# A change to a kernel

A Trainium2 kernel in Tile. Each change is traced through the code before it is run; then its result is given, and at the end why.

## The inputs

From the reference program:

~~~python
D_MODEL = 1024
BATCH = 1
SEQ = 1024
DEPTH = 1
MEM_LEN = 256
NORM_EPS = 1e-6
MLA_HEADS = 8
MLA_NOPE_DIM = 64
MLA_ROPE_DIM = 32
MLA_QK_DIM = MLA_NOPE_DIM + MLA_ROPE_DIM
MLA_V_DIM = 64
MLA_Q_RANK = 192
MLA_KV_RANK = 128
ROPE_BASE = 10000.0
Q_BLOCK = 128
HG_HEADS = 4
HG_KEY_DIM = 128
HG_VAL_DIM = 128
HG_CHUNK = 64
MLA_WIDTH = MLA_HEADS * MLA_V_DIM
HG_FWIDTH = HG_HEADS * HG_KEY_DIM
HG_WIDTH = HG_HEADS * HG_VAL_DIM
MIX_WIDTH = MLA_WIDTH + HG_WIDTH
IN_SIZES = (MLA_Q_RANK, MLA_KV_RANK, MLA_ROPE_DIM, HG_FWIDTH, HG_FWIDTH, HG_FWIDTH, HG_WIDTH, HG_WIDTH)
IN_WIDTH = sum(IN_SIZES)
X_HEADS = 4
X_HEAD_DIM = D_MODEL // X_HEADS
MOE_GROUPS = 8
MOE_PER_GROUP = 8
MOE_EXPERTS = MOE_GROUPS * MOE_PER_GROUP
MOE_TOP_K = 2
MOE_HIDDEN = 256
MOE_BLOCK = 128
_first_inputs = first_inputs
SSM_GROUP = 16
SSM_WIDTH = D_MODEL // 2
SSM_GROUPS = SSM_WIDTH // SSM_GROUP
SSM_STATE = 64
CONV_WIDTH = D_MODEL
CONV_K = 3
D_FF = 4 * D_MODEL
DT_MIN = 1e-3
DT_MAX = 1e-1
def setup_inputs(seed=0):
    out = dict(first_inputs(seed))
    for name, value in second_inputs(seed + 1).items():
        if name != "x":
            out[name + "_2"] = value
    return out
def setup_inputs(seed=0):
    import zlib
    import numpy as np
    out = dict(_drawn_inputs(seed))
    spreads = {}
    factors = {'norm_ffn': 8.0,
     'moe_w_group': 3.831,
     'moe_b_group': 8.0,
     'moe_w_expert': 4.103,
     'moe_b_expert': 8.0,
     'moe_w_gate': 3.809,
     'moe_w_up': 3.583,
     'moe_w_down': 3.585,
     'norm_mix_g_2': 59.373,
     'b_in_2': 59.419,
     'lam_re_2': 64.0,
     'lam_im_2': 64.0,
     'log_dt_2': 64.0,
     'ssm_b_re_2': 64.0,
     'ssm_b_im_2': 64.0,
     'ssm_c_re_2': 64.0,
     'ssm_c_im_2': 64.0,
     'ssm_d_2': 200.0,
     'w_glu_a_2': 3.276,
     'w_glu_b_2': 23.905,
     'conv_b_2': 200.0,
     'norm_mlp_g_2': 200.0,
     'norm_final_g_2': 22.885}
    for name, (base, spread) in spreads.items():
        noise = np.random.default_rng([zlib.crc32(name.encode()), seed]).standard_normal(out[name].shape)
        drawn = base * np.exp(spread * noise) if base else spread * noise
        out[name] = jnp.asarray(drawn.astype(out[name].dtype))
    for name, factor in factors.items():
        out[name] = (out[name] * factor).astype(out[name].dtype)
    return out
~~~

## The kernel

This version passes the check below. Parts that the changes do not touch are left out, as marked.

~~~python
import math
from functools import partial
from itertools import chain
from contextlib import ExitStack, nullcontext
import numpy as np
import concourse.bass as bass
import concourse.tile as tile
from concourse import mybir
F32 = mybir.dt.float32
F32R = mybir.dt.float32r
I32 = mybir.dt.int32
AF = mybir.ActivationFunctionType
ALU = mybir.AluOpType
AX = mybir.AxisListType
PSUM = bass.MemoryType.PSUM
NOSYNC = mybir.DependencyInfo(mybir.DependencyClass.NoSync, mybir.DependencyReason.DATA)
DRAM = bass.MemoryType.DRAM
T = 1024
D = 1024
# ... lines 20 to 26 left out
def _vec_columns(inp):
    cols, at = [], 0
    def put(name, a):
# ... lines 30 to 34 left out
        cols.append(p.reshape(n, 128).T)
# ... lines 36 to 56 left out
def host_arrays(inp):
# ... lines 58 to 69 left out
    for h in range(4):
        s = slice(h * 128, h * 128 + 128)
# ... lines 72 to 117 left out
    for l in range(6):
        m = 1 << l
        masks.append(((s // (2 * m)) == (t // (2 * m))) & ((s // m) != (t // m)))
# ... lines 121 to 134 left out
    def matmul(self, *a, **k):
        return self._add(self.nc.tensor.matmul, a, k)
    def transpose(self, *a, **k):
        return self._add(self.nc.tensor.transpose, a, k)
class Builder:
# ... lines 140 to 143 left out
        self.T = TensorQueue(nc, tc)
    def pool(self, name, bufs=1, ctx=None, **kw):
# ... lines 146 to 155 left out
    def split(self, hi, lo, src, scale=None, engine=None):
        nc = self.nc
        if scale is None:
            self.last_split = nc.scalar.activation(hi, src, AF.Copy)
            (engine or nc.vector).tensor_sub(lo, src, hi.bitcast(F32))
        else:
            nc.scalar.activation(hi, src, AF.Copy, scale=scale)
# ... lines 163 to 183 left out
    def banks(self, fill=0, **bufs):
# ... lines 185 to 188 left out
        def pool(c, n, b):
            self.pp[n] = c.enter_context(self.tc.tile_pool(name="ps_" + n, bufs=b, space=PSUM, reuse_waits="tile"))
        if fill and not self.pp:
# ... lines 192 to 194 left out
    def psum(self, name="mm"):
        name = self.alias.get(name, name)
        if name == "fill":
            if self.fills is None:
                self.fills, self.nfill = self.pp[name].tile([128, 512], F32, name=name), 0
            self.nfill += 1
            return self.fills[:, self.nfill % 2 * 256:self.nfill % 2 * 256 + 256]
        return self.pp[name].tile([128, 2, 512] if name == "s" else [128, 512], F32, name=name)
# ... lines 203 to 217 left out
    def bcast_rows(self, col, n=NT, out=None):
        nc = self.nc
        for h in range(-(-n // 4)):
            p = self.psum("ax")
            w = min(4, n - 4 * h)
            for j in range(w):
                i = 4 * h + j
                self.T.transpose(p[:, j * 128:(j + 1) * 128], col[:, i:i + 1].to_broadcast([128, 128]), self.ident)
            nc.scalar.activation(out[:, h * 512:h * 512 + w * 128], p[:, :w * 128], AF.Copy)
# ... lines 227 to 237 left out
    def run(self):
# ... lines 239 to 246 left out
        self.pp = {}
# ... lines 248 to 253 left out
        self.ident, self.ones, self.invf = cst[:, :128], cst[:, 128:136], cst[:, 136:152]
# ... lines 255 to 273 left out
        self.hd = self.dp.tile([T, D], F32, name="hd")
        self.cd = self.dp.tile([2 * T, D], F32, name="cd")
        self.banks(mm=3, pv=1, ax=3, s5=1)
# ... lines 277 to 301 left out
    def phase1(self, p1, xp, cx, c1):
        nc, A = self.nc, self.A
        HS = [slice(0, 512), slice(512, 1024)]
        with ExitStack() as ch:
            hp, jp, ip = [self.pool(n, ctx=ch, side="right") for n in ("p1h", "p1j", "p1i")]
            def tile(name, shape=(128, 512), bufs=2, dt=F32):
                p = ip if name in ("tf0", "tf1", "q", "z") else jp if name in ("f0", "f1", "k0", "k1", "gs0", "gs1", "msk") else hp
                return p.tile(list(shape), dt, name=name, bufs=bufs)
# ... lines 310 to 312 left out
            for k in range(8):
                hi = xp.tile([128, T], F32R, name=f"xh{k}")
                lo = xp.tile([128, T], F32R, name=f"xl{k}")
                for hs in range(2):
# ... lines 317 to 319 left out
                    xs.append(x)
                self.xg.append((hi, lo))
# ... lines 322 to 334 left out
            for hs in range(2):
                c = slice(hs * 4, hs * 4 + 4)
                nc.vector.tensor_copy(rcol[:, c], self.rstd_col(self.col_sums([(a[hs], 0, 128) for a in acc], 4), 4, 1.0 / D))
# ... lines 338 to 354 left out
            for h in range(4):
# ... lines 356 to 364 left out
                if h < 3:
# ... lines 366 to 368 left out
                    if h == 2:
                        tails.append(tail)
# ... lines 371 to 394 left out
    def latents(self, p1, tile):
        nc, A = self.nc, self.A
        HS = [slice(0, 512), slice(512, 1024)]
# ... lines 398 to 402 left out
        for b in range(3):
# ... lines 404 to 406 left out
            for hs in range(2):
# ... lines 408 to 416 left out
                c = slice(hs * 4, hs * 4 + 4)
                if b == 1:
# ... lines 419 to 421 left out
                    for i in range(4):
                        self.T.transpose(p[:, i * 32:(i + 1) * 32], z[64:96, i * 128:(i + 1) * 128],
                                            self.ident[64:96, 64:96])
                    nc.scalar.activation(self.kr[:, c], p[:, :128].rearrange("p (i d) -> p i d", d=32), AF.Copy)
# ... lines 426 to 428 left out
                yield
    def gemm_fm(self, wb, xg, half, kk=8, m=128, order=None):
        p = self.psum()
        hs = slice(half * 512, half * 512 + 512)
        self.mm3(p[:m], [((wb[0][:, k, :m], wb[1][:, k, :m]), (xg[k][0][:, hs], xg[k][1][:, hs])) for k in order or range(kk)])
        return p
    def hgrn_in(self, h, tile, into, first=None):
        nc, A = self.nc, self.A
        HS = [slice(0, 512), slice(512, 1024)]
        def pre(b):
            wb = b == 0 and first or self.weight(A["w_h"][h * 5 + b], [128, 8, 128])
            for half in range(2):
# ... lines 441 to 443 left out
                yield half, z
# ... lines 445 to 447 left out
        for d in range(2):
            for half, z in pre(d):
                th = tile("tf%d" % d, bufs=4)
                nc.scalar.activation(th, z, AF.Tanh, scale=0.5)
                tf[d].append(th)
                yield
        for b, dst in ((2, q), (3, None), (4, g)):
            for half, z in pre(b):
                if dst is None:
                    p = self.psum("ax")
                    for j in range(4):
                        self.T.transpose(p[:, j * 128:(j + 1) * 128], z[:, j * 128:(j + 1) * 128], self.ident)
                    nc.scalar.activation(vt[:, half * 4:half * 4 + 4], p.rearrange("p (a b) -> p a b", a=4), AF.Copy)
                else:
# ... lines 462 to 465 left out
                    dst.append(t)
                yield
    def hgrn_head(self, h, cur, lb, og, tile):
        nc = self.nc
        HS = [slice(0, 512), slice(512, 1024)]
# ... lines 471 to 476 left out
        def levels(half):
            f, k = [], []
            for d in range(2):
# ... lines 480 to 483 left out
                f.append(ft)
                k.append(kt)
            ks = tile("th")
            nc.gpsimd.tensor_add(ks, k[0], k[1])
            p = self.psum("ax")
            for j in range(4):
                js = slice(j * 128, (j + 1) * 128)
                self.T.matmul(p[:, js], ks[:, js], q[half][:, js], start=True, stop=True)
            At_ = tile("At", bufs=4)
            At[half] = At_
            nc.vector.tensor_tensor(At_.rearrange("p (a b) -> p a b", a=4), p.rearrange("p (a b) -> p a b", a=4),
                                    self.ident[:, None, :].to_broadcast([128, 4, 128]), op=ALU.mult)
            qd = []
            for d in range(2):
                qt = tile("qd%d" % d) if h < 3 else tile("z") if half else tile("tf%d" % d, bufs=4)
                nc.vector.tensor_mul(qt, q[half], f[d])
                qd.append(qt)
# ... lines 501 to 503 left out
            for l in range(6):
# ... lines 505 to 509 left out
                nc.scalar.activation(vw(qm)[:, :, 1], vw(qd[0])[:, :, 1], AF.Copy)
                nc.scalar.activation(vw(qm)[:, :, 0], vw(qd[1])[:, :, 0], AF.Copy)
                nc.scalar.activation(vw(km)[:, :, 0], vw(kd[0])[:, :, 0], AF.Copy)
                nc.scalar.activation(vw(km)[:, :, 1], vw(kd[1])[:, :, 1], AF.Copy)
                p = self.psum("ax")
                for j in range(4):
                    js = slice(j * 128, (j + 1) * 128)
# ... lines 517 to 530 left out
                yield
            for d in range(2):
# ... lines 533 to 536 left out
                for j in range(4):
                    self.T.transpose(p[:, j * 128:(j + 1) * 128], kd[d][:, j * 128:(j + 1) * 128], self.ident)
                nc.scalar.activation(kt, p.rearrange("p (a b) -> p a b", a=4), AF.Copy)
                for w in range(2):
                    ws = slice(w * 64, w * 64 + 64)
                    p = self.psum("ax")
                    for j in range(4):
                        self.T.matmul(p[:, j * 128:(j + 1) * 128], kt[ws, j], vt[ws, half * 4 + j],
                                         start=True, stop=True)
                    nc.scalar.activation(U[d][:, half * 8 + w:half * 8 + 8:2],
                                         p.rearrange("p (a b) -> p a b", a=4), AF.Copy)
            yield
        def both():
            if h < 3:
                for half in range(2):
                    yield from levels(half)
            else:
                for _ in zip(levels(0), levels(1)):
                    yield
        def tail():
            bank = "ax" if h < 2 else "mm"
            for a in range(14):
# ... lines 559 to 561 left out
                if a % 2:
                    yield
            for half in range(2):
                p = self.psum(bank)
                for j in range(4):
                    js = slice(j * 128, (j + 1) * 128)
                    mm = [(vt[:, half * 4 + j], At[half][:, js], js)]
                    for w in range(2):
                        c = half * 8 + j * 2 + w
                        cs = slice(j * 128 + w * 64, j * 128 + w * 64 + 64)
                        if c > 0:
                            mm.append((U[0][:, c - 1], QD[0][half][:, cs], cs))
                        if c < 15:
                            mm.append((U[1][:, c + 1], QD[1][half][:, cs], cs))
# ... lines 576 to 581 left out
                yield
                ro = self.rstd_col(self.col_sums([(sq, 0, 128)], 4, bank), 4, 0.25 / 128)
                p = self.psum(bank)
                for j in range(4):
                    self.T.transpose(p[:, j * 128:(j + 1) * 128], ro[:, j:j + 1].to_broadcast([128, 128]), self.ident)
# ... lines 587 to 591 left out
                yield
        return both(), tail()
    def sincos(self, pool, ang, n, name):
# ... lines 595 to 597 left out
        for bits in (9, 9, 9):
            e = math.floor(math.log2(rest))
            c = math.floor(rest / 2.0 ** (e - bits + 1)) * 2.0 ** (e - bits + 1)
            parts.append(c)
            rest -= c
        parts.append(rest)
        magic = 1.5 * 2.0 ** 23
        out = []
        for j, quarter in enumerate((0.0, 0.25)):
# ... lines 607 to 618 left out
            out.append(o)
        return out
    def mla_start(self, p1, cx):
# ... lines 622 to 668 left out
        pp = self.pool("mla_p", ctx=cx)
        self.qkv, self.qp = {}, [pp, None]
        def prep(pr):
# ... lines 672 to 675 left out
            w = [pp.tile([128, 640], F32R, name="w" + x, bufs=1) for x in "hl"]
# ... lines 677 to 680 left out
            for i in range(NT):
                ts = slice(i * 128, (i + 1) * 128)
# ... lines 683 to 689 left out
                yield
# ... lines 691 to 695 left out
                nc.scalar.activation(k[:, i, :, 0:64], p[:, 0:128].rearrange("p (h d) -> p h d", h=2), AF.Copy,
                                     scale=self.rkv[:, i:i + 1])
                yield
            ss = self.sm.tile([128, NT, 2], F32, name="ss", bufs=2)
            for i0 in (0, 4):
                t = slice(i0, i0 + 4)
                s3 = pp.tile([128, 4, 2, 96], F32, name="s2", bufs=1)
# ... lines 703 to 712 left out
            for i0 in (0, 4):
                t = slice(i0, i0 + 4)
                s2 = pp.tile([128, 4, 2, 96], F32, name="s2", bufs=1)
                nc.scalar.activation(s2, q[:, t], AF.Square)
                nc.vector.tensor_reduce(ss[:, t], s2, axis=AX.X, op=ALU.add)
            for i0 in (0, 4):
                t = slice(i0, i0 + 4)
                t4 = pp.tile([128, 4, 4, 2, 16], F32, name="s2", bufs=1)
# ... lines 721 to 728 left out
        def values():
            v = self.qkv[0][2] = self.value_tile(0)
            w = self.weight(A["wqkv"][0, :, 320:448], [128, 128])
            for i in range(NT):
                ts = slice(i * 128, (i + 1) * 128)
# ... lines 734 to 736 left out
                if i % 2:
                    yield
        return prep, values, gk, kv
    def mla_phase(self, prep, values, gk, kv):
        nc = self.nc
        HS = [slice(0, 512), slice(512, 1024)]
        with ExitStack() as cx:
# ... lines 744 to 748 left out
            def turn(qk, hh, out):
                for n, src, g in (("k", qk[1], gk), ("q", qk[0], None)):
                    dst = [tp.tile([96, T], F32R, name=n + "T" + x, bufs=2) for x in "hl"]
                    out.append(dst)
                    for i in range(4):
                        p = self.psum("fill")
                        for j in range(2):
                            self.T.transpose(p[:96, j * 128:(j + 1) * 128], src[:, i * 2 + j, hh], self.ident)
                        cs = slice(i * 256, i * 256 + 256)
                        self.split(dst[0][:, cs], dst[1][:, cs], p[:96], g)
                        yield
            def scores(kT, qT, sq, hh, i, sums):
                ts = slice(i * 128, (i + 1) * 128)
# ... lines 762 to 771 left out
            def flip(i, P, st):
# ... lines 773 to 775 left out
                js = slice(i % 2 * 128, i % 2 * 128 + 128)
                for k4 in range(2):
                    p = self.psum("ax")
                    for kk in range(4):
                        self.T.transpose(p[:, kk * 128:(kk + 1) * 128],
                                         P[:, (k4 * 4 + kk) * 128:(k4 * 4 + kk + 1) * 128], self.ident)
# ... lines 782 to 784 left out
            def product(pr, hh, i, PT, v, sums, st):
                rows, other = (slice(0, 64), slice(64, 128)) if hh == 0 else (slice(64, 128), slice(0, 64))
# ... lines 787 to 799 left out
                for j in range(4):
                    self.T.transpose(p[:, j * 128:(j + 1) * 128],
                                        sums[:, 1, j:j + 1].to_broadcast([128, 128]), self.ident)
                rb, t = [lp.tile([128, 512], F32, name="at" + x, bufs=1) for x in "rt"]
                nc.scalar.activation(rb[rows], p[rows], AF.Copy)
                nc.scalar.activation(t[rows], pv[other], AF.Copy)
# ... lines 806 to 808 left out
                nc.scalar.activation(hl[0][rows], t[rows], AF.Copy)
# ... lines 810 to 814 left out
            def between(pr):
                if pr == 0:
                    yield from values()
                if pr < 4:
                    yield from turn(self.qkv[pr], 1, turned[2 * pr + 1])
                    if pr < 3:
                        yield from prep(pr + 1)
                    for _ in kv:
                        yield
                    if pr < 3:
                        while at[0] < self.LAST:
                            yield
                        yield from turn(self.qkv[pr + 1], 0, turned[2 * pr + 2])
# ... lines 828 to 861 left out
    def out_proj(self, gp):
        nc, A = self.nc, self.A
        HS = [slice(0, 512), slice(512, 1024)]
# ... lines 865 to 874 left out
    def residual_gemm(self, rp, wname, mix, old, new, gain, order=range(8)):
        nc, A = self.nc, self.A
        HS = [slice(0, 512), slice(512, 1024)]
# ... lines 878 to 893 left out
    def cross_kv(self, mp):
# ... lines 895 to 899 left out
        def start():
# ... lines 901 to 909 left out
            nc.vector.tensor_copy(rc, self.rstd_col(self.col_sums([(acc, 0, 128)], 2), 2, 1.0 / D))
            nc.vector.tensor_mul(rq, rc, rc)
            nc.vector.tensor_mul(gk, self.v("x_q_norm", 0, 2), self.v("x_k_norm", 0, 2))
        def keys(h):
            kz = []
            for b in (2 * h, 2 * h + 1):
# ... lines 916 to 922 left out
                kz.append((z, sq))
                yield
# ... lines 925 to 929 left out
            for j in range(2):
                self.T.transpose(p[:, j * 128:(j + 1) * 128], rk[:, j:j + 1].to_broadcast([128, 128]), self.ident)
# ... lines 932 to 937 left out
            yield
        def values(h):
            wb = [self.weight(A["xwv"][h, k4], [128, 4, 256], mp if k4 else None) for k4 in range(2)]
            for i in range(2):
                ks = slice(i * 128, (i + 1) * 128)
                p = self.psum()
                self.mm3(p[:, :256],
                         [((mh[:, k, ks], ml[:, k, ks]), (wb[k // 4][0][:, k % 4], wb[k // 4][1][:, k % 4]))
# ... lines 946 to 949 left out
                yield
        def step(h):
            if h < 0:
                start()
                yield
            else:
                yield from keys(h)
                yield from values(h)
        return step
    def cross(self, c3, gp, ch, ce):
        nc, A = self.nc, self.A
        HS = [slice(0, 512), slice(512, 1024)]
        c5, cq = ExitStack(), ExitStack()
        s5 = self.s5_prep(self.pool("s5p", ctx=c5))
        kp = self.pool("xkv", ctx=cq)
        r1 = kp.tile([128, 3, NT], F32, name="r1")
        nc.vector.tensor_copy(r1[:, 0], self.rstd_col(self.col_sums([(self.acc1, 0, 128)]), NT, 1.0 / D))
# ... lines 967 to 971 left out
        def queries(h):
# ... lines 973 to 977 left out
            for j in range(2):
# ... lines 979 to 989 left out
                q.append((qh, ql))
# ... lines 991 to 995 left out
        def attend(h, q, t, xk, xv, o):
            for half in range(2):
                PT = [[qp.tile([128, 512], F32R, name=f"xPT{b}{x}", bufs=2) for x in "hl"] for b in range(2)]
                for j2 in range(2):
# ... lines 1000 to 1002 left out
                    for jj in range(2):
                        i = half * 4 + j2 * 2 + jj
                        ts = slice(i * 128, (i + 1) * 128)
# ... lines 1006 to 1017 left out
                    for b in range(2):
                        for jj in range(2):
                            self.T.transpose(pt[:, b * 256 + jj * 128:b * 256 + jj * 128 + 128],
                                                P[:, jj, b * 128:(b + 1) * 128], self.ident)
# ... lines 1022 to 1024 left out
                for j in range(2):
                    p = self.psum("pv")
                    cs = slice(j * 128, j * 128 + 128)
# ... lines 1028 to 1048 left out
        s5()
# ... lines 1050 to 1064 left out
        def after(m, g):
# ... lines 1066 to 1068 left out
            for hs in range(2):
                p = self.psum(("pv", "mm")[hs])
                for i in range(4):
                    c = (4 * hs + i) * 128
                    self.T.transpose(p[:, i * 128:(i + 1) * 128], g[:, c:c + 128], self.ident)
                nc.scalar.activation(row[:, 4 * hs:4 * hs + 4].rearrange("p i q -> p (i q)"), p, AF.Copy)
            nc.sync.dma_start(self.hd.rearrange("(i p) c -> p i c", p=128)[:, :, m * 128:(m + 1) * 128], row)
        last = None
        for m in range(8):
# ... lines 1078 to 1090 left out
            for hs in range(2):
# ... lines 1092 to 1096 left out
                nc.scalar.activation(g[:, HS[hs]], xh, AF.Copy, scale=self.v("norm_ffn", m))
# ... lines 1098 to 1108 left out
        nc.vector.tensor_copy(r2, self.rstd_col(self.col_sums([(acc, 0, 128)]), NT, 1.0 / D))
        lt = hp.tile([128, T], F32, name="hg", bufs=2)[:72]
        for hs in range(2):
            nc.scalar.activation(lt[:, HS[hs]], pl[hs][:72], AF.Copy)
        cr.close()
        self.eraw.append((self.pool("moe_w1", ctx=ce, side="right"), 4))
        self.expert_loads(4)
        return lt, r2
    def route(self, hp, mp, lt, r2):
# ... lines 1118 to 1123 left out
        for h in range(2):
            p = self.psum()
            for j in range(4):
                i = 4 * h + j
                self.T.transpose(p[:, j * 72:(j + 1) * 72], lt[:, i * 128:(i + 1) * 128], self.ident[:72, :72])
# ... lines 1129 to 1133 left out
        def tile(name, shape):
            return hp.tile([128] + list(shape), F32, name=name, bufs=1)
# ... lines 1136 to 1181 left out
        before = tile("before", (GROUPS, 2 * NT))
# ... lines 1183 to 1191 left out
        V.tensor_tensor(before, before, ohf, op=ALU.mult)
        V.tensor_reduce(rank, before.rearrange("p e i -> p i e"), axis=AX.X, op=ALU.add)
        for j, w in enumerate((w1, w2)):
            js = slice(j * NT, j * NT + NT)
# ... lines 1196 to 1201 left out
        def table(k, n):
# ... lines 1203 to 1207 left out
            p = self.psum("s5" if k else "pv")[:, :n * GROUPS]
# ... lines 1209 to 1211 left out
        def rows():
            for j in range(2):
                js = slice(j * NT, j * NT + NT)
# ... lines 1215 to 1220 left out
    def left_over(self, hp, mp, scan, ohf, before, rank, vals):
# ... lines 1222 to 1224 left out
        def tile(name, shape):
            return hp.tile([128] + list(shape), F32, name=name, bufs=1)
# ... lines 1227 to 1232 left out
        blk = tile("blk", (2, 2 * NT))
        over = mp.tile([128, 2, 2 * NT], F32, name="over")
        V.tensor_reduce(over[:, 0], before.rearrange("p e i -> p i e"), axis=AX.X, op=ALU.add)
        self.floor128(blk[:, 0], rank, 0.0)
        V.tensor_scalar(blk[:, 1], rank, 127.5, -1000.0, op0=ALU.is_lt, op1=ALU.mult)
        V.scalar_tensor_tensor(blk[:, 1], blk[:, 0], -1.0, blk[:, 1], op0=ALU.add, op1=ALU.add)
        V.tensor_add(over[:, 0], over[:, 0], blk[:, 1])
        V.scalar_tensor_tensor(over[:, 1], blk[:, 0], -128.0, rank, op0=ALU.mult, op1=ALU.add)
        pt = self.psum("ax")
        self.T.transpose(pt[:GROUPS, :128], inc, self.ident)
# ... lines 1243 to 1287 left out
    def expert_loads(self, n):
        for _ in range(n):
            part = next(self.parts, None)
            if part:
                (g, m), i = MEMBERS[part[0]], part[1]
                self.raws.append(self.expert_load(g + GROUPS * m, i))
# ... lines 1294 to 1326 left out
    def expert_rows(self, X, h, x):
        p = self.psum("ax")
        for k in range(4):
            c = (4 * h + k) * 128
            self.T.transpose(p[:, k * 128:(k + 1) * 128], X[:, c:c + 128], self.ident)
# ... lines 1332 to 1351 left out
    def expert_turn(self, hid, t):
        p = self.psum("ax")
        for k in range(2):
            self.T.transpose(p[:, k * 128:(k + 1) * 128], hid[:, k], self.ident)
        self.split(*[x.rearrange("p k s -> p (k s)") for x in t], p[:, :256])
        return t
    def expert_down(self, ps, t, w, first, last):
        for m in range(2):
            ns = slice(m * 512, m * 512 + 512)
# ... lines 1361 to 1364 left out
    def expert_out(self, y, ps, sidx, wslot):
        nc = self.nc
        y = y.rearrange("p (a b) -> p a b", a=2)
        nc.scalar.activation(y[:, 0], ps[:, 0], AF.Copy, scale=wslot)
        nc.vector.tensor_scalar(y[:, 1], ps[:, 1], wslot, None, op0=ALU.mult)
        nc.gpsimd.indirect_dma_start(out=self.cd, out_offset=bass.IndirectOffsetOnAxis(ap=sidx, axis=0),
                                     in_=y.rearrange("p a b -> p (a b)"), in_offset=None,
                                     bounds_check=2 * T - 1, oob_is_err=False)
    def experts(self):
        nc, tc = self.nc, self.tc
        with ExitStack() as cx:
# ... lines 1376 to 1378 left out
            X = [self.wp.tile([128, D], F32, name="wraw", bufs=1)]
            x1, et = self.expert_tiles(ep, 1), self.turn_tiles(ep)
            X += [ep.tile([128, D], F32, name=f"X{i}") for i in range(1, 4)]
            nc.scalar.activation(X[0], w[0][1][:, 1].bitcast(F32), AF.Copy, scale=0.0)
# ... lines 1383 to 1385 left out
            for i in range(3):
                zero = x[i % 2][0].bitcast(F32).rearrange("p k s -> p (k s)")[:, None, :].to_broadcast([128, 2, 512])
                nc.vector.tensor_scalar(X[1 + i].rearrange("p (a b) -> p a b", a=2), zero, 0.0, None, op0=ALU.mult)
            nxt, hid, ps, n = None, None, None, len(MEMBERS)
            for c, (g, m) in enumerate(MEMBERS + [(GROUPS, 0)]):
                t = []
                def turn():
                    t.extend(self.expert_turn(hid, et if c == 1 else self.turn_tiles(ep)))
                def rows():
                    nxt.append(self.expert_rows(X[1 + g % 3], 0, self.expert_tiles(ep, 0)))
                if c < n:
                    if c:
                        self.expert_loads(len(self.raws) < 2 and 2 - len(self.raws))
                        with tc.issue_after(rows_done.ins) if c == 1 else nullcontext():
                            w = [self.expert_split(ep, self.raws.pop(0)) for _ in range(2)]
                    if m == 0:
                        x = nxt or x
                        if g + 1 < GROUPS:
                            self.gather(X[1 + g % 3], gidx[:, g + 1:g + 2])
                    nxt = []
                    ahead = c + 1 < n and MEMBERS[c + 1][1] == 0
                    up = self.expert_up(ep, x, w, rslot[:, g:g + 1], mslot[:, m, g:g + 1], [turn] * (c > 0) + [rows] * ahead)
                else:
                    turn()
                if c:
                    gp, mp = MEMBERS[c - 1]
                    last = c == n or MEMBERS[c][1] == 0
                    if mp == 0:
                        ps = self.psum("s")
                    self.expert_loads(not self.raws)
                    self.expert_down(ps, t, self.expert_split(ep, self.raws.pop(0)), mp == 0, last)
                    if last:
                        self.expert_out(X[1 + (gp - 1) % 3 if gp else 0], ps, sidx[:, gp:gp + 1], wslot[:, gp:gp + 1])
                if nxt:
                    nxt.append(self.expert_rows(X[1 + g % 3], 1, self.expert_tiles(ep, 1)))
                hid = up
            over, vals, ovx = self.over
            blocks = nc.values_load(ovx[0:1, 3 * OVER:], min_val=0, max_val=OVER,
                                    skip_runtime_bounds_check_because="2048 rows leave at most 15 blocks over")
            with tc.For_i(0, blocks) as i:
                to = [x[:, 0:1] if x.shape[1] == GROUPS else x[:, :, 0:1] for x in self.slots]
                ro = [x.rearrange("p (i s) -> p i s", i=NT) for x in X[1:3]]
                sg = ep.tile([128, 256], F32, name="esg")
                hid = ep.tile([128, 2, 128], F32, name="ehid")
                bo = sg[:, 0:2 * NT * (NV + 1)].rearrange("p (c k) -> p c k", k=NV + 1)
                nc.vector.tensor_scalar(bo[:, :, NV], over[:, 0], 0.0, None, op0=ALU.is_equal)
                nc.vector.tensor_tensor(bo[:, :, 0:NV], vals, bo[:, :, NV:].to_broadcast([128, 2 * NT, NV]), op=ALU.mult)
                nc.vector.tensor_scalar(over[:, 0], over[:, 0], -1.0, None, op0=ALU.add)
                one, tok, count = X[1][:, 0:128], X[1][:, 128:256], hid[:, 0]
                nc.vector.tensor_scalar(one, self.ident, 0.0, 1.0, op0=ALU.mult, op1=ALU.add)
                nc.vector.tensor_scalar(tok, self.ident, vals[:, 0, 0:1], None, op0=ALU.mult)
                p = self.psum()
                self.T.matmul(p[:, :128], one, tok, start=True, stop=True)
                nc.vector.tensor_scalar(count, p[:, :128], -1.0, None, op0=ALU.add)
                p = self.psum()
                for j in range(2):
                    self.rows(ro[j], count, over[:, 1, j * NT:j * NT + NT])
                for c in range(2 * NT):
                    self.T.matmul(p[:, :NV], ro[c // NT][:, c % NT], bo[:, c, 0:NV], start=c == 0, stop=c == 2 * NT - 1)
                self.fill_rows(to, hid[:, 1, 0:NV + 4, None], p[:, 0:1])
                self.fill_slots(to, hid[:, 1, 0:NV + 4, None], p[:, 1:NV])
                self.gather(X[1], to[0])
                x = [self.expert_rows(X[1], h, self.expert_tiles(ep, h)) for h in range(2)]
                ps = self.psum("s")
                for m in range(3):
                    e = nc.values_load(ovx[0:1, m * OVER:m * OVER + OVER][:, bass.ds(i, 1)], engines=[mybir.EngineType.SP],
                                       min_val=0, max_val=63,
                                       skip_runtime_bounds_check_because="clamped when the table is made")
                    w = [self.expert_split(ep, self.expert_load(e, j)) for j in range(3)]
                    hid = self.expert_up(ep, x, w[:2], to[3], to[4][:, m])
                    self.expert_down(ps, self.expert_turn(hid, self.turn_tiles(ep)), w[2], m == 0, m == 2)
                self.expert_out(X[1], ps, to[1], to[2])
    def combine(self, cx, sink):
        nc = self.nc
        xp = self.pool("combx", side="right", ctx=cx)
        bp = self.pool("comb", ctx=cx)
        for half in range(2):
            xs, ys = [], []
            for m in range(8):
                x = xp.tile([128, 512], F32, name="cx", bufs=12)
# ... lines 1466 to 1481 stand in the diff
    def s5_prep(self, pp):
        nc, A = self.nc, self.A
        V, G = nc.vector, nc.gpsimd
        self.s5w = self.dp.tile([4, 128, 4, 2, 128], F32, name="s5w")
        self.s5y = self.dp.tile([4, 128, 4, 2, 128], F32, name="s5y")
        self.s5e = self.dp.tile([4, 128, 2, 4, 128], F32, name="s5e")
        self.s5k = self.dp.tile([16, 32, 112 + 128], F32, name="s5k")
        self.s5t = self.dp.tile([128, 32, 128], F32, name="s5t")
        self.s5d = self.dp.tile([128, 16], F32, name="s5d")
        def step():
            def tile(name, shape, bufs=1):
                return pp.tile([128] + list(shape), F32, name=name, bufs=bufs)
            par, b, c = tile("par", (3, 16)), tile("b", (2, 16, 16)), tile("c", (2, 16, 16))
            nc.sync.dma_start(par, A["s5p"])
            nc.sync.dma_start(b, A["s5b"])
# ... lines 1497 to 1502 stand in the diff
            t = tile("t", (9, 16))
            dt, mag, ang, den, er, q1, q2, tm, mag8 = [t[:, j] for j in range(9)]
            nc.scalar.activation(dt, par[:, 2], AF.Exp)
            V.tensor_mul(tm, lr, dt)
            nc.scalar.activation(mag, tm, AF.Exp)
            V.tensor_mul(ang, li, dt)
            sin, cos = self.sincos(pp, ang, 16, "s5")
            def cmul(dst, x, y, tmp, e):
                e.tensor_mul(tmp[0], x[1], y[1])
                e.tensor_mul(tmp[1], x[0], y[1])
                e.tensor_mul(tmp[2], x[1], y[0])
                e.tensor_mul(dst[0], x[0], y[0])
                e.tensor_sub(dst[0], dst[0], tmp[0])
                e.tensor_add(dst[1], tmp[1], tmp[2])
            pw = tile("pw", (2, 9, 16))
            ptm = tile("ptm", (3, 4, 16))
            V.memset(pw[:, 0, 0], 1.0)
            V.memset(pw[:, 1, 0], 0.0)
            V.tensor_mul(pw[:, 0, 1], mag, cos)
            V.tensor_mul(pw[:, 1, 1], mag, sin)
            for m in (1, 2, 4):
                cmul([pw[:, r, m + 1:2 * m + 1] for r in range(2)], [pw[:, r, 1:m + 1] for r in range(2)],
                     [pw[:, r, m:m + 1].to_broadcast([128, m, 16]) for r in range(2)],
                     [ptm[:, j, :m] for j in range(3)], V)
            V.tensor_mul(den, lr, lr)
            V.tensor_mul(tm, li, li)
            V.tensor_add(den, den, tm)
            V.reciprocal(den, den)
            V.tensor_scalar(er, pw[:, 0, 1], -1.0, None, op0=ALU.add)
            ei = pw[:, 1, 1]
            V.tensor_mul(q1, er, lr)
            V.tensor_mul(tm, ei, li)
            V.tensor_add(q1, q1, tm)
            V.tensor_mul(q1, q1, den)
            V.tensor_mul(q2, ei, lr)
            V.tensor_mul(tm, er, li)
            V.tensor_sub(q2, q2, tm)
            V.tensor_mul(q2, q2, den)
            ph = tile("ph", (2, 10, 16))
            V.tensor_copy(ph[:, 0, 0], cos)
            V.tensor_copy(ph[:, 1, 0], sin)
            for j in range(9):
                x = [ph[:, r, j] for r in range(2)]
                cmul([ph[:, r, j + 1] for r in range(2)], x, x, [ptm[:, jj, 0] for jj in range(3)], V)
            V.tensor_mul(mag8, mag, mag)
            V.tensor_mul(mag8, mag8, mag8)
            V.tensor_mul(mag8, mag8, mag8)
            nc.gpsimd.dma_start(self.s5d, mag8)
            for blk in range(4):
                Q = slice(blk * 4, blk * 4 + 4)
                e = tile("e", (2, 4, 128))
                G.memset(e[:, 0, :, 0:1], 1.0)
                G.memset(e[:, 1, :, 0:1], 0.0)
                et = tile("et", (3, 4, 64))
                for l in range(7):
                    m = 1 << l
                    cmul([e[:, r, :, m:2 * m] for r in range(2)], [e[:, r, :, 0:m] for r in range(2)],
# ... lines 1560 to 1570 stand in the diff
                    cmul([w1[:, r] for r in range(2)],
                         [pw[:, r, 7::-1, qq:qq + 1].to_broadcast([128, 8, 16]) for r in range(2)],
                         [bb[:, r, None].to_broadcast([128, 8, 16]) for r in range(2)],
                         [tmp[:, j, :8] for j in range(3)], V)
                    p = self.psum("s5")
                    for r in range(2):
                        self.T.transpose(p[:, r * 128:(r + 1) * 128], w1[:, r].rearrange("p j c -> p (j c)"),
                                            self.ident)
                    o = tile("w1t", (256,))
                    nc.scalar.activation(o, p[:, :256], AF.Copy)
                    nc.scalar.dma_start(self.s5w[blk][:, q], o.rearrange("p (r n) -> p r n", r=2))
                    ca = tile("ca", (2, 9, 16), 5)
                    cmul([ca[:, r] for r in range(2)],
                         [pw[:, r, :, qq:qq + 1].to_broadcast([128, 9, 16]) for r in range(2)],
                         [c[:, r, qq, None].to_broadcast([128, 9, 16]) for r in range(2)],
                         [tmp[:, j] for j in range(3)], V)
                    V.tensor_scalar(ca[:, 1], ca[:, 1], -1.0, None, op0=ALU.mult)
# ... lines 1588 to 1603 stand in the diff
    def block2(self):
        nc, A = self.nc, self.A
        HS = [slice(0, 512), slice(512, 1024)]
        self.x3d = self.dp.tile([8, 128, T], F32, name="x3d")
        self.x4d = self.dp.tile([8, 128, T], F32, name="x4d")
        cbd = self.dp.tile([2, 8, 128, T], F32, name="cbd")
        c4 = ExitStack()
        cx = ExitStack()
        xp = self.pool("x3g", ctx=cx)
        xg = [[xp.tile([128, T], F32R, name=f"yh{m}"), xp.tile([128, T], F32R, name=f"yl{m}")] for m in range(8)]
        with ExitStack() as cs:
            sp = self.pool("sink", ctx=cs)
            acc = sp.tile([128, T], F32, name="acc3")
            def sink(m, half, x):
                self.split(xg[m][0][:, HS[half]], xg[m][1][:, HS[half]], x, self.v("norm_mix_g_2", m))
                if m == 0:
                    nc.scalar.activation(acc[:, HS[half]], x, AF.Square)
                else:
                    s = sp.tile([128, 512], F32, name="s3", bufs=2)
                    nc.scalar.activation(s, x, AF.Square)
                    nc.gpsimd.tensor_add(acc[:, HS[half]], acc[:, HS[half]], s)
                nc.scalar.dma_start(self.x3d[m][:, HS[half]], x)
            r3 = xp.tile([128, NT], F32, name="r3")
            rb = xp.tile([128, T], F32, name="rb3")
            for half in self.combine(cs, sink):
                c = slice(half * 4, half * 4 + 4)
                nc.vector.tensor_copy(r3[:, c], self.rstd_col(self.col_sums([(acc[:, HS[half]], 0, 128)], 4), 4, 1.0 / D))
                self.bcast_rows(r3[:, c], 4, out=rb[:, HS[half]])
        self.out("x3", lambda o: [(o.rearrange("(h p) t -> h p t", p=128), self.x3d)])
        cz = ExitStack()
        zp = self.pool("z", ctx=cz)
        z = [[zp.tile([128, T], F32R, name=f"z{x}{b}") for x in "hl"] for b in range(4)]
        with ExitStack() as cs:
            self.s5(self.pool("s5", ctx=cs), xg, rb, z)
            self.conv(self.pool("conv", ctx=cs), xg, rb, cbd)
        self.out("z", lambda o: [(o[b * 128:(b + 1) * 128], z[b][0].bitcast(F32)) for b in range(4)])
        mg = self.pool("mg", side="right", ctx=c4)
        m1 = [mg.tile([128, T], F32, name="mg", bufs=17) for _ in range(8)]
        m2 = [mg.tile([128, T], F32, name="mg", bufs=17) for _ in range(8)]
        with ExitStack() as cs:
            tp = self.pool("gate", ctx=cs)
            for i in range(8):
                w = self.weight(A["wgab"][i], [128, 8, 128])
                wa, wb = [x[:, :4] for x in w], [x[:, 4:] for x in w]
                for hs in range(2):
                    p = self.gemm_fm(wb, z, hs, kk=4)
                    sb = tp.tile([128, 512], F32, name="sb", bufs=2)
                    nc.scalar.activation(sb, p, AF.Sigmoid)
                    p = self.gemm_fm(wa, z, hs, kk=4)
                    nc.vector.tensor_mul(m1[i][:, HS[hs]], p, sb)
                for name, at, dst in (("w2gs", 28, None), ("w2gc", 36, m2[i])):
                    wb = self.weight(A[name][i], [128, 8, 128])
                    for hs in range(2):
                        p = self.gemm_fm(wb, xg, hs)
                        t = tp.tile([128, 512], F32, name="gt", bufs=2)
                        nc.vector.tensor_mul(t, p, rb[:, HS[hs]])
                        if dst is None:
                            nc.scalar.activation(t, t, AF.Sigmoid, bias=self.v("b_in_2", at + i))
                            nc.gpsimd.tensor_mul(m1[i][:, HS[hs]], m1[i][:, HS[hs]], t)
                        else:
                            nc.scalar.activation(dst[:, HS[hs]], t, AF.Sigmoid, bias=self.v("b_in_2", at + i))
        cz.close()
        cx.close()
        cm = ExitStack()
        with ExitStack() as cs:
            cp = self.pool("cb", ctx=cs)
            cb = []
            for m in range(8):
                cb.append([cp.tile([128, T], F32R, name=f"cb{m}{x}") for x in "hl"])
                for x in range(2):
                    nc.sync.dma_start(cb[m][x].bitcast(F32), cbd[x, m])
            mer = []
            for i in range(8):
                wb = self.weight(A["wco"][i], [128, 8, 128])
                ts = []
                for hs in range(2):
                    p = self.gemm_fm(wb, cb, hs)
                    t = cp.tile([128, 512], F32, name="mt", bufs=4)
                    nc.vector.tensor_mul(t, p, m2[i][:, HS[hs]])
                    nc.vector.tensor_add(t, t, m1[i][:, HS[hs]])
                    ts.append(t)
# ... lines 1685 to 1687 left out
                mer.append((h, l))
# ... lines 1689 to 1697 left out
        nc.vector.tensor_copy(r4, self.rstd_col(self.col_sums([(self.acc1, 0, 128)]), NT, 1.0 / D))
# ... lines 1699 to 1704 left out
    def s5(self, sp, xg, rb, z):
        nc, A = self.nc, self.A
        V, G = nc.vector, nc.gpsimd
        ud, yd = [self.dp.tile([4, 8, 128, 128], F32, name=x) for x in ("ud", "yd")]
        def tile(name, shape, bufs=1, dt=F32):
            return sp.tile([128] + list(shape), dt, name=name, bufs=bufs)
# ... lines 1711 to 1713 left out
        for b in range(4):
# ... lines 1715 to 1723 left out
            us.append(u)
        for b in range(4):
# ... lines 1726 to 1751 left out
            G.tensor_add(r_[:, 0], r_[:, 0], t[:, 0])
            G.tensor_sub(r_[:, 1], r_[:, 1], t[:, 1])
# ... lines 1754 to 1760 left out
            G.tensor_mul(t2[:, 0], sc[:, 0], er)
# ... lines 1762 to 1764 left out
            G.tensor_mul(t3[:, 0], sc[:, 0], ei)
# ... lines 1766 to 1768 left out
            for w in range(2):
                ws = slice(w * 64, w * 64 + 64)
                p = self.psum("ax")
                for q in range(4):
                    o = p[:, q * 128:(q + 1) * 128]
                    self.T.matmul(o, TT[:, 2 * q + w], U[:, 2 * q + w], start=True, stop=False)
                    for r in range(2):
                        self.T.matmul(o, w3[ws, q, r], st[ws, r, q, 0:128], start=False, stop=r == 1)
                nc.scalar.activation(Y[:, :, w], p.rearrange("p (q k) -> p q k", q=4), AF.Copy)
# ... lines 1778 to 1783 left out
            nc.scalar.activation(z[b][0].rearrange("p (k i) -> p k i", i=8), nat, AF.Copy)
            V.tensor_sub(z[b][1].rearrange("p (k i) -> p k i", i=8), nat,
                         z[b][0].bitcast(F32).rearrange("p (k i) -> p k i", i=8))
    def conv(self, cp, xg, rb, cbd):
        nc, A = self.nc, self.A
        V = nc.vector
        for i in range(8):
# ... lines 1791 to 1794 left out
            for n, at in (("c", 12), ("v", 20), ("b", 4)):
                wb = self.weight(A["w2" + n][i], [128, 8, 128])
                bias = self.v("b_in_2", at + i)
                for hs in range(2):
                    sl = slice(hs * 512, hs * 512 + 512)
# ... lines 1800 to 1819 left out
    def mlp(self, ap, rb):
        nc, A = self.nc, self.A
        HS = [slice(0, 512), slice(512, 1024)]
        with ExitStack() as cx:
# ... lines 1824 to 1828 left out
            for g in range(8):
                hid = []
                for b in range(4):
# ... lines 1832 to 1839 left out
                    hid.append(hl)
# ... lines 1841 to 1853 left out
            r5 = self.rstd_col(self.col_sums([(acc, 0, 128)]), NT, 1.0 / D)
# ... lines 1855 to 1860 left out
def kernel(**inputs):
# ... lines 1862 to 1867 left out
    O = {"y": nc.dram_tensor("y_dram", (D, T), F32, kind="ExternalOutput").ap()}
# ... lines 1869 to 1873 left out
~~~

## The check

Each version is built for the chip and then run in the instruction-level simulator with its race detector on. The run must end, and the outputs must be finite and agree with the reference within bounds. A version can fail by a data race, a semaphore race, a deadlock, NaN or inf, wrong values, a read of memory that it has not written, or a refusal by the build. The simulator fills memory that was never written with NaN and refuses most reads of bytes that still belong to an earlier tile. Tile gives a tile its slot at its first write; tiles of one tag take their slots in the order in which the code first writes them, while other ready work may be reordered; a deadlock over slots is found when the kernel is built. The race detector takes semaphore waits and drains, with what follows from them, as order. Queue order serves between TensorE's matmuls and transposes, except in the row-tile case below; on another engine it does not order a compute instruction's write after an earlier compute instruction's read, whatever the distance. It also counts as data races, when nothing orders them, two engines on one PSUM bank and 32-partition quadrant, reads included; two matmuls from different row tiles of one tiling mode into one bank and quadrant; and two Pool instructions in which different Q7 cores both read or both write the same 16 partitions, the cores being counted from each operand's start partition. A wait on an engine's compute instruction covers its earlier compute instructions. Most reads of SBUF or PSUM bytes last written under another tensor's name are refused, padding included.

## Change 1, to the kernel above

~~~diff
--- before.py
+++ after.py
@@ -1466,16 +1466,15 @@
                 nc.scalar.dma_start(x, self.x2d[m][:, half * 512:half * 512 + 512])
                 xs.append(x)
             for i in range(half * 4, half * 4 + 4):
+                y = [bp.tile([128, D], F32, name="cy", bufs=10) for c in range(2)]
                 for c in range(2):
-                    y = bp.tile([128, D], F32, name="cy", bufs=10)
-                    nc.sync.dma_start(y, self.cd[c * T + i * 128:c * T + (i + 1) * 128])
-                    ys.append(y)
+                    nc.sync.dma_start(y[c], self.cd[c * T + i * 128:c * T + (i + 1) * 128])
+                (nc.gpsimd if i % 2 else nc.vector).tensor_add(y[0], y[0], y[1])
+                ys.append(y[0])
             for m in range(8):
                 p = self.psum("ax")
                 for j in range(4):
-                    for c in range(2):
-                        self.T.matmul(p[:, j * 128:(j + 1) * 128], ys[2 * j + c][:, m * 128:(m + 1) * 128],
-                                         self.ident, start=c == 0, stop=c == 1)
+                    self.T.transpose(p[:, j * 128:(j + 1) * 128], ys[j][:, m * 128:(m + 1) * 128], self.ident)
                 nc.vector.tensor_add(xs[m], p, xs[m])
                 sink(m, half, xs[m])
             yield half
@@ -1497,6 +1496,8 @@
             nc.sync.dma_start(c, A["s5c"])
             zero = tile("zero", (4, 112))
             G.memset(zero, 0.0)
+            bz = tile("bz", (2, 4, 2, 32))
+            G.memset(bz, 0.0)
             for g in range(8):
                 nc.gpsimd.dma_start(self.s5k[:, g * 4:g * 4 + 4, 0:112], zero[:16])
             lr, li = par[:, 0], par[:, 1]
@@ -1560,11 +1561,11 @@
                          [ph[:, r, 3 + l, Q, None].to_broadcast([128, 4, m]) for r in range(2)],
                          [et[:, j, :, :m] for j in range(3)], V)
                 nc.gpsimd.dma_start(self.s5e[blk], e)
-                cas, bbs = [], []
+                cas, bbs = [], bz[:, blk % 2]
                 for q in range(4):
                     qq = blk * 4 + q
                     tmp = tile("tmp", (3, 9, 16))
-                    bb = tile("bb", (2, 16), 5)
+                    bb = tile("bb", (2, 16), 2)
                     cmul([bb[:, r] for r in range(2)], [b[:, r, qq] for r in range(2)],
                          [x[:, qq:qq + 1].to_broadcast([128, 16]) for x in (q1, q2)], [tmp[:, j, 0] for j in range(3)], V)
                     w1 = tile("w1", (2, 8, 16))
@@ -1588,16 +1589,16 @@
                     nc.gpsimd.dma_start(self.s5y[blk][:, q].rearrange("p r (m c) -> p r m c", c=16), ca[:, :, 1:9])
                     cas.append(ca)
                     bbs.append(bb)
+                pk = self.psum("s5")
+                for q in range(4):
+                    for r in range(2):
+                        self.T.matmul(pk[:32, q * 128:(q + 1) * 128], bbs[:, q, r],
+                                      cas[q][:, r, 0:8].rearrange("p m c -> p (m c)"), start=r == 0, stop=r == 1)
+                ks = pp.tile([32, 4, 128], F32, name="ks")
+                nc.scalar.activation(ks, pk[:32].rearrange("p (q n) -> p q n", q=4), AF.Copy)
                 for w in range(2):
-                    ws = slice(w * 64, w * 64 + 64)
-                    pk = self.psum("s5")
-                    for q in range(4):
-                        for r in range(2):
-                            self.T.matmul(pk[:16, q * 128:(q + 1) * 128], bbs[q][ws, r],
-                                             cas[q][ws, r, 0:8].rearrange("p m c -> p (m c)"), start=r == 0, stop=r == 1)
-                    ks = pp.tile([16, 4, 128], F32, name="ks")
-                    nc.scalar.activation(ks, pk[:16].rearrange("p (q n) -> p q n", q=4), AF.Copy)
-                    nc.scalar.dma_start(self.s5k[:, blk * 8 + w:blk * 8 + 8:2, 112:240], ks)
+                    nc.scalar.dma_start(self.s5k[:, blk * 8 + w:blk * 8 + 8:2, 112:240], ks[w * 16:w * 16 + 16])
+                yield
             for j in range(8):
                 nc.gpsimd.dma_start(self.s5t[j * 16:(j + 1) * 16], self.s5k[:, :, 112 - 16 * j:240 - 16 * j])
         return step
~~~

### Trace

1. The hunks in order.
- Hunk 1 (`combine`): the two `cy` tiles ([128, 1024] fp32, bufs=10) of each `i` are summed in SBUF on VectorE or GpSimd. The two accumulating matmuls per 128-column block of an "ax" bank become one transpose.
- Hunk 2 (`s5_prep.step`): a new tile `bz` [128, 2, 4, 2, 32], zeroed by GpSimd.
- Hunk 3: `bbs` changes from a list to the slice `bz[:, blk % 2]`, shape [128, 4, 2, 32]. Tag `bb` drops from 5 slots to 2.
- Hunk 4: one "s5" bank per `blk`, written at `pk[:32]` with a 128-row contraction. `ks` becomes [32, 4, 128], with two DMAs into `s5k`. A `yield` is added inside `step`. The line `bbs.append(bb)` stays as context.

2. Hunk 1, slots. For half 0, `i` = 0..3 allocates eight `cy` tiles, which take slots 0..7 of 10. The `y[1]` tiles are last read by `tensor_add(y[0], y[0], y[1])`, and the `y[0]` tiles by the transposes at `m` = 7. Half 1 needs eight more tiles. Two slots are free at once, four come back after the adds, and the last four come back after half 0's transposes. Can a half-0 transpose depend on a half-1 load? It reads only `ys` of half 0 and `self.ident`, so no cycle forms.

3. Hunk 1, values and legality. The old matmul computed `ys[2j+c][:, m-block].T @ ident`, summed over `c`, which is the transpose of the sum. The new code sums first and then transposes `ys[j][:, m*128:(m+1)*128]` into `p[:, j*128:(j+1)*128]`. For `j` = 0..3 that covers columns 0..511 of one fp32 bank, each written once with no accumulation. `ys` is reset per half by `xs, ys = [], []`, so `ys[j]` for `j` = 0..3 is row block `half*4 + j`, as needed. The GpSimd add has SBUF operands only, all starting at partition 0, so each Q7 core stays on its own 16 partitions. It reads both DMA results and writes `y[0]`, which the transpose reads. Tile tracks these as read-after-write edges on the tile. `nc.vector.tensor_add(xs[m], p, xs[m])` takes one PSUM input, which is within the VectorE limit of one PSUM tensor input. This hunk closes on all counts.

4. Hunk 2. `bz` costs 2·4·2·32·4 = 2048 bytes per partition, while `bb` gives back 3 slots of 128 bytes. The total space cannot be formed from the printed lines. `G.memset(bz, 0.0)` writes every byte of `bz` under its own name, so reading it is legal and returns zeros.

5. Hunks 3 and 4, the type of `bbs`. Before the change `bbs` was `[]` and `bbs.append(bb)` filled it. After the change `bbs = bz[:, blk % 2]` is an access pattern, the result of slicing a tile. The line `bbs.append(bb)` is printed as unchanged context in hunk 4, inside `for q in range(4)`. If the body of `step` is traced, the first trip (`blk` = 0, `q` = 0) calls `append` on an access pattern. The new reads index it as `bbs[:, q, r]`, so it is meant as a tensor. No printed line writes `bb` into `bz`. Lines 1571 to 1587 are printed in the kernel and use `bb` only for `w1`. So whether this line is ever reached is the question for the next step.

6. The added `yield`. `step` had no `yield` in any printed line before the change: its body is printed in full between the kernel text and the diff, ending in `return step` of `s5_prep`. With `yield` inside `for blk in range(4)`, `step` becomes a generator function. In `cross` the printed lines are `s5 = self.s5_prep(self.pool("s5p", ctx=c5))` and the bare statement `s5()`. The diff does not touch `cross`. In the passing version `s5()` runs the whole body once. After the change `s5()` only makes a generator object, which is dropped without being iterated. A second call elsewhere in the left-out lines of `cross` would have run the whole body twice in the passing version, and would be inert in the same way. None of the body of `step` is traced. This corrects the concern of step 5: `bbs.append(bb)` is never executed, so it raises nothing at build.

7. What goes with the body. All these writers vanish:
- `nc.gpsimd.dma_start(self.s5d, mag8)`
- `nc.gpsimd.dma_start(self.s5e[blk], e)`
- `nc.scalar.dma_start(self.s5w[blk][:, q], ...)`
- `nc.gpsimd.dma_start(self.s5y[blk][:, q]..., ca[:, :, 1:9])`
- both groups of writes to `self.s5k`
- `nc.gpsimd.dma_start(self.s5t[j*16:(j+1)*16], ...)`

The six DRAM tiles are still created, since `self.dp.tile(...)` stands outside `step`. Under the change no instruction writes them. The pool "s5p" gets no tiles, and the "s5" bank loses its users here. The readers of these six tiles waited on those instructions.

8. The readers. `Builder.s5` uses `TT[:, 2 * q + w]`, `w3[ws, q, r]`, `er` and `ei`. Their shapes match `s5t` ([128, 32, 128], eight matrices per `b`), `s5y` ([128, 4, 2, 128] per block) and `s5e`. The loads are in lines 1711 to 1768, which are partly left out. The tables exist only as these `self.` attributes, so the passing version must read them there. For `b` = 0 the first load reads a DRAM tile that no instruction wrote. The same holds for `b` = 1, 2 and 3. The check lists a read of memory never written as a failure of its own. If the load were let through, the NaN fill would reach the matmul `self.T.matmul(o, TT[:, 2 * q + w], U[:, 2 * q + w], start=True, ...)`, then `Y`, `z`, `m1` and the output. These tiles are read without a first write. Whether the builder refuses that is not shown in the printed lines, and the Trainium skill does not say.

9. The rest of hunk 4, as if traced. `bbs[:, q, r]` is [128, 32] and `cas[q][:, r, 0:8]` is [128, 128], giving `pk[:32, q*128:(q+1)*128]`. The groups run one after another with `start=r == 0`, on disjoint columns of one quadrant, so each finishes before the next clears bits. `bz` holds only zeros, so `ks` would be zero and the values wrong. `bb` with 2 slots is released after the `w1` multiply. `ks[w*16:w*16+16]` as a DMA source matches the 16 rows of `s5k`. None of this is reached.

10. Weighing. Hunk 1 is sound. The certain fault on every schedule is the generator: `s5()` traces nothing, and `s5w`, `s5y`, `s5e`, `s5t` and `s5d` are read in `block2` with no writer. The first event is that read of unwritten DRAM, ahead of any NaN in the output. A refusal at build for a tile read without a write, and NaN flowing through if the DMA read is not refused, are the possible alternatives. The `append` error and the all-zero `bz` lie behind code that never runs. The forecast is a failure by reading memory that was never written.

Verdict before the run: it reads memory that it has not written, or goes out of bounds (chance of passing: 2 in 100).

### Result

The version produced NaN or inf.

~~~text
NonfiniteError: s5w_8742 has 131072 nan elements, 100%
~~~

## Trying a fix

Steps 6 and 7 found this: the `yield` makes `s5()` inert. The message's 131072 elements, 100% NaN, are one block of `s5w`, 128·4·2·128. Repair must run the body, so the `yield` goes; step 5's `append` must then become copies of `bb` into `bz`.

~~~diff
--- before.py
+++ after.py
@@ -1589,5 +1589,7 @@
                     nc.gpsimd.dma_start(self.s5y[blk][:, q].rearrange("p r (m c) -> p r m c", c=16), ca[:, :, 1:9])
                     cas.append(ca)
-                    bbs.append(bb)
+                    for w in range(2):
+                        ws = slice(w * 64, w * 64 + 64)
+                        V.tensor_copy(bbs[ws, q, :, w * 16:w * 16 + 16], bb[ws])
                 pk = self.psum("s5")
                 for q in range(4):
@@ -1599,5 +1601,4 @@
                 for w in range(2):
                     nc.scalar.dma_start(self.s5k[:, blk * 8 + w:blk * 8 + 8:2, 112:240], ks[w * 16:w * 16 + 16])
-                yield
             for j in range(8):
                 nc.gpsimd.dma_start(self.s5t[j * 16:(j + 1) * 16], self.s5k[:, :, 112 - 16 * j:240 - 16 * j])
~~~

The plain call traces the whole body again, so every table gets its writer. Each 64-partition half of `bb` lands in its own 16 columns, and the zeros elsewhere make the 128-row product equal the two old 64-row ones. The main risk is space: `bz` adds 2048 bytes per partition while `bb` returns 384, and the pool's margin is not printed. The order of writes and matmuls on `bz` is tracked by Tile. Chance of passing: 88 in 100.

The patched version was refused by the build.

~~~text
ValueError: Not enough space for pool "xq" with 70.1875 kb per partition, max_allocated=0 in MemoryType.SB. There was 69.5625 kb per partition left
  Pool allocated at kernel.py:148
  line 1872, in kernel: with ExitStack() as ctx:
~~~

### A second try, on top of the first

The first fault is gone: with the `yield` removed the body is traced, so "s5p" takes its space, and a space fault hidden until now shows. Pool "xq" asks for 70.1875 kb per partition and 69.5625 are left, 0.625 kb or 640 bytes short. `bz` costs 2·4·2·32·4 = 2048 bytes and `bb` gives back 3·128 = 384, a growth of 1664 in "s5p", which is likely still open there. A repair has to free at least 640 bytes, and 1664 to rule out a later pool. `zero` costs 4·112·4 = 1792 bytes, and its 448 zeros are read only by the eight loads into `s5k`, before the first copy into `bz`. The 512 zeros of `bz` can serve them, which keeps both halves of `bz` and the five `ca` slots.

~~~diff
--- before.py
+++ after.py
@@ -1495,8 +1495,7 @@
             nc.sync.dma_start(b, A["s5b"])
             nc.sync.dma_start(c, A["s5c"])
-            zero = tile("zero", (4, 112))
-            G.memset(zero, 0.0)
             bz = tile("bz", (2, 4, 2, 32))
             G.memset(bz, 0.0)
+            zero = bz.rearrange("p a q r c -> p (a q r c)")[:, :448].rearrange("p (g n) -> p g n", n=112)
             for g in range(8):
                 nc.gpsimd.dma_start(self.s5k[:, g * 4:g * 4 + 4, 0:112], zero[:16])
~~~

Without the `zero` tile the pool takes 1664 − 1792 = −128 bytes against the passing version, so no pool opened beside it should run short. The new risk is a write after read: the copies of `bb` into `bz` must wait for the eight DMAs that read its zeros. Tile tracks both through the same tile, and those DMAs depend only on the memset, so no cycle forms. The block product is untested but its indices match. Chance of passing: 89 in 100.

The patched version passed the check.

The run confirms that the plain call fills the tables, that the `bz` products agree with the reference, and that the pools fit; it was not run on a chip. The patch cures the fault. It gives up the `yield`; draining it at the printed `s5()` was the other place. That "s5p" is still open at "xq" was a guess at left-out lines. Of "the copies of `bb` into `bz`", those at partitions 64 to 127 need not wait, since `zero[:16]` covers partitions 0 to 15; nor need those of `q` = 3 in an odd `blk`, which write elements 448 to 511, past the 448 that `zero` takes.

## Why change 1 failed

A function whose body contains `yield` runs none of it until it is iterated; that rule comes from the code's language. Before the change `step` had no `yield`, so the bare call traced everything. The messages add the rest: an unwritten DRAM table reads as NaN, and a pool is refused when its tiles exceed the space left beside the open pools. That second refusal was hidden while "s5p" held no tiles. A chip would be harmed by the first fault too (not run): the tables are never computed, so the state-space path uses stale DRAM contents.

The trace in hindsight. Steps 6 and 7 hold and decide the case. Step 10 rightly put the unwritten table ahead of any NaN in the output, but its forecast of the kind of failure, and the verdict with it, is false: the run reported NaN, not a read of memory never written. Step 8 expected the NaN fill, if the load was let through, to travel on to the output; the run stopped at the table itself. It left `s5w` without a named reader, and the load is in left-out lines. Settled by the run: the build does not refuse a DRAM tile read without a write. Step 5's fault lay behind code that was never traced, and the patched version replaces it with the copies into `bz`. Step 4 left the space total open, and that total did fail once the body was traced; taking the zeros from `bz` brought "s5p" below its size in the passing kernel.

To carry over. When a change adds `yield` to a helper that emits instructions, check every call site: a bare call such as `s5()` emits nothing, and the DRAM tables it should write are read unwritten, which in this run surfaced as NaN. Code that is not traced also takes no space, so count its tiles before reviving it.
